# A change to a kernel

A Trainium2 kernel in raw Bass. Each change is traced through the code before it is run; then its result is given, and at the end why.

## The inputs

From the reference program:

~~~python
D_MODEL = 1024
BATCH = 1
SEQ = 256
DEPTH = 2
ATTN_WIDTH = D_MODEL // 2
RNN_WIDTH = D_MODEL - ATTN_WIDTH
DIFF_HEAD_DIM = 64
N_DIFF_HEADS = ATTN_WIDTH // (2 * DIFF_HEAD_DIM)
V_HEAD_DIM = 2 * DIFF_HEAD_DIM
ROT_DIM = DIFF_HEAD_DIM // 4
ROPE_THETA = 500000.0
LRU_BLOCK = 64
N_LRU_BLOCKS = RNN_WIDTH // LRU_BLOCK
CONV_WIDTH = 4
LRU_C = 8.0
D_FF = 4 * D_MODEL
PLE_DIM = 256
Q_BLOCK = 128
EPS = 1e-6
IN_WIDTH = 3 * ATTN_WIDTH + 2 * RNN_WIDTH
DEPTH_2 = 4
N_MIXERS = 3
N_A = (DEPTH_2 + 2) // 3
N_B = (DEPTH_2 + 1) // 3
N_C = DEPTH_2 // 3
N_HEADS = 16
HEAD_DIM = D_MODEL // N_HEADS
D_FF_2 = ((8 * D_MODEL // 3 + 127) // 128) * 128
ROT_DIM_2 = HEAD_DIM // 4
NEG = -1e30
MOBA_BLOCK = 256
MOBA_TOPK = 3
MOBA_Q_CHUNK = 32
MLA_Q_RANK = 384
MLA_KV_RANK = 256
MLA_NOPE = 64
MLA_ROPE = 32
MLA_V = 64
MLA_IN = MLA_Q_RANK + MLA_KV_RANK + MLA_ROPE
_drawn_inputs = setup_inputs
def setup_inputs(seed=0):
    out = dict(first_inputs(seed))
    for name, value in second_inputs(seed + 1).items():
        if name != "x":
            out[name + "_2"] = value
    return out
def setup_inputs(seed=0):
    import zlib
    import numpy as np
    out = dict(_drawn_inputs(seed))
    spreads = {}
    factors = {'lam_q': 3.231,
     'b_gate_a': 8.0,
     'b_gate_x': 8.0,
     'g_ple': 6.744,
     'norm_ffn1_2': 4.065,
     'norm_ffn2_2': 4.866,
     'mla_q_norm_2': 8.0,
     'mla_kv_norm_2': 8.0,
     'final_norm_2': 2.783}
    for name, (base, spread) in spreads.items():
        noise = np.random.default_rng([zlib.crc32(name.encode()), seed]).standard_normal(out[name].shape)
        drawn = base * np.exp(spread * noise) if base else spread * noise
        out[name] = __import__('jax').numpy.asarray(drawn.astype(out[name].dtype))
    for name, factor in factors.items():
        out[name] = (out[name] * factor).astype(out[name].dtype)
    return out
~~~

## The kernel

This version passes the check below. Parts that the changes do not touch are left out, as marked.

~~~python
import math
from contextlib import ExitStack
import numpy as np
import concourse.bass as bass
from concourse import mybir
P = 128
SEQ, D = 256, 1024
TT = SEQ // P
KT = D // P
CH = 2048
RAW, SPLIT = 6, 3
HALF = CH // 2
# ... lines 13 to 17 left out
HEADS, HD = 16, 64
# ... lines 19 to 24 left out
THETA = 500000.0
MIXERS = ["stick", "moba", "mla", "stick"]
CAUSAL = P + SEQ
CHUNKS_MIX_A, CHUNKS_PLE = 14, 5
CHUNKS_MLP, CHUNKS_FFN = 2 * PAIRS_A, 3 * PAIRS_B
CHUNKS_MIX_B = {"stick": 16, "moba": 16, "mla": 12}
N_CHUNKS = (DEPTH_A * (CHUNKS_MIX_A + CHUNKS_MLP + CHUNKS_PLE)
            + DEPTH_B * 2 * CHUNKS_FFN + sum(CHUNKS_MIX_B[m] for m in MIXERS))
assert N_CHUNKS % RAW == 0
# ... lines 34 to 41 stand in the diff
        self.known, self.take = known, take
        self.sems, self.count, self.marks = {}, {}, {}
# ... lines 44 to 48 left out
    def sig(self, name, key, by=1):
        sem = self.sem(name)
        self.count[name] += by
        assert (name, key) not in self.marks, (name, key)
        self.marks[name, key] = self.count[name]
        return sem, by
    def when(self, name, key):
        return self.sem(name), 1 if self.known is None else self.known[name, key]
# ... lines 57 to 69 left out
def write(nc, known, stream, x, pT, positions, gains, gains_T, lam_qk, lru_cols, gates, consts, out):
# ... lines 71 to 74 left out
    with ctx:
        def sb(name, shape, dt=f32):
            return ctx.enter_context(nc.sbuf_tensor(name, shape, dt))
        S = Signals(known, lambda name: ctx.enter_context(nc.semaphore(name)))
        sig, when = S.sig, S.when
# ... lines 80 to 87 left out
        gain = sb("gain", [P, D])
# ... lines 89 to 91 left out
        cst = sb("cst", [P, C_END])
# ... lines 93 to 95 left out
        bfc = sb("bfc", [P, 3, P], bf16)
        tri_r = sb("tri_r", [P, P], f32r)
# ... lines 98 to 104 stand in the diff
            n = int(np.prod(shape))
            v = big[:, at:at + n]
            if len(shape) == 2:
                return v.rearrange("p (a b) -> p a b", a=shape[0])
            if len(shape) == 3:
                return v.rearrange("p (a b c) -> p a b c", a=shape[0], b=shape[1])
            return v
        f_act, f_hid, f_gate, f_up, f_bg, f_bu, f_sum = [cut(512 * i, 512) for i in range(7)]
        def two(ap):
            return ap.rearrange("p (a t) -> p a t", a=2)
        hid = cat[:, 0:6, :, :].rearrange("p (s f) a t -> p s f a t", s=3)
        a_q, a_k = cut(0, 4, SEQ), cut(1024, 4, SEQ)
        a_v = cut(2048, TT, 512)
        a_gr, a_xc, a_r, a_i, a_a, a_th = [cut(3072 + 1024 * i, 4, SEQ) for i in range(6)]
        a_x = cut(9216, 4, SEQ + 3)
        a_bd = xn[:, 0, :].rearrange("p (m f) -> p m f", m=8)
        a_o = cut(5120, TT, 512)
        a_dump = cut(7168, 8, P)
        rb_cos, rb_sin = a_x[:, 0, 3:3 + SEQ], diag
# ... lines 124 to 131 stand in the diff
        att_T = flat_xn[:, 4 * CAUSAL:4 * CAUSAL + 512]
        keep_lo = cat[:, 6:8, :, :].rearrange("p k a t -> p (k a t)")[:, 0:2 * CAUSAL].rearrange("p (a b) -> p a b", a=2)
# ... lines 134 to 146 left out
        def split_hi(act, c, j=0, i=0):
# ... lines 148 to 153 left out
            act.activation(w_hi[:, k % SPLIT, :], raw[:, k % RAW, :], ACT.Copy).then_inc(hi_done, 1)
        def split_lo(dve, c, j=0, i=0):
            k = c + j
            if isinstance(i, int) and k + RAW * i >= N_CHUNKS:
                return
            dve.wait_ge(hi_done, k + 1 + RAW * i)
            dve.tensor_tensor(w_lo[:, k % SPLIT, :], raw[:, k % RAW, :], w_hi[:, k % SPLIT, :],
                              ALU.subtract).then_inc(lo_done, 1)
        def half_hi(act, j):
            act.wait_ge(*(when("half_in", 0) if j == 0 else (raw_full[0], 16)))
            p = slice(j * HALF, (j + 1) * HALF)
            act.activation(w_hi[:, 0, p], raw[:, 0, p], ACT.Copy).then_inc(*(sig("half_hi", 0) if j == 0 else (hi_done, 1)))
# ... lines 166 to 175 left out
        def used(eng, k, i=0):
            eng.wait_ge(chunk_used, k + 1 + RAW * i)
        def columns_by_steps(pe, c, dst, tiles, kts, width, i=0, src=None, m=P, after=None):
# ... lines 179 to 187 left out
            for f, kt in order:
                at = kt * width + f * m
# ... lines 190 to 203 left out
        def rows(pe, c, dst, src, kts, n, start, stop, i=0, view=None, acc_done=None, after=None, before_last=None,
                 between=None, by_tile=False):
# ... lines 206 to 270 left out
        def factor_act(act, n):
            for t in range(TT):
                h_ready(act, n, t, 0)
                h_ready(act, n, t, 1)
                to = xn[:, t, :] if n != BRIDGE + 1 else cut(4096 + D * t, D)
                act.activation(to, h[:, t, :], ACT.Square, accum_out=ss[:, t:t + 1]).then_inc(*sig("sumsq", (n, t)))
# ... lines 277 to 285 left out
        def spread_act(act, n, kind):
            if kind not in ("mlp", "ple", "end"):
                act.wait_ge(*when("spread", n))
                act.activation(rb, acc[:, 3, 0:SEQ] if kind == "ffn" else tb[:, 3, 0:SEQ], ACT.Copy).then_inc(*sig("rb", n))
        def spread(pe, n, to=tb[:, 3, 0:SEQ]):
            pe.wait_ge(*when("diag", n))
            pe.matmul(to, every, diag, start=True, stop=True).then_inc(*sig("spread", n))
        def newton(dve, root, mean, a, b, out_, key):
# ... lines 294 to 296 left out
            dve.tensor_tensor(b, a, a, ALU.mult).then_inc(*sig("own", (key, "sq")))
            dve.wait_ge(*when("own", (key, "sq")))
            dve.tensor_tensor(b, b, mean, ALU.mult).then_inc(*sig("own", (key, "xm")))
            dve.wait_ge(*when("own", (key, "xm")))
            dve.tensor_scalar(b, b, -0.5, 1.5, ALU.mult, ALU.add).then_inc(*sig("own", (key, "nt")))
            dve.wait_ge(*when("own", (key, "nt")))
            dve.tensor_tensor(out_, b, a, ALU.mult).then_inc(*sig("own", (key, "rstd")))
# ... lines 304 to 313 left out
        def factor_dve(dve, n, kind):
            if n == BRIDGE + 1:
                for t in range(TT):
                    dve.wait_ge(*when("sumsq", (n, t)))
                dve.tensor_scalar(ms, ss, 1.0 / D, EPS, ALU.mult, ALU.add).then_inc(*sig("meansq", BRIDGE))
                newton(dve, rms, ms, r0, r1, first_rstd, BRIDGE)
                dve.tensor_tensor(r2, first_rstd, first_rstd, ALU.mult).then_inc(*sig("own", "bridge0"))
# ... lines 321 to 323 left out
                dve.tensor_tensor(ss2, ss2, r2, ALU.mult).then_inc(*sig("own", "bridge1"))
                dve.wait_ge(*when("own", "bridge1"))
                dve.tensor_scalar(ms, ss2, 1.0 / D, EPS, ALU.mult, ALU.add).then_inc(*sig("meansq", n))
                newton(dve, rms, ms, r0, r1, rstd, n)
                dve.tensor_tensor(rstd, rstd, first_rstd, ALU.mult).then_inc(*sig("own", "bridge2"))
                dve.wait_ge(*when("own", "bridge2"))
            else:
                for t in range(TT):
                    dve.wait_ge(*when("sumsq", (n, t)))
                dve.tensor_scalar(ms, ss, 1.0 / D, EPS, ALU.mult, ALU.add).then_inc(*sig("meansq", n))
                newton(dve, rms, ms, r0, r1, rstd, n)
            if kind == "mlp":
                dve.tensor_tensor(row_scale, rstd, rstd, ALU.mult).then_inc(*sig("own", (n, "scale")))
                dve.wait_ge(*when("own", (n, "scale")))
            if kind == "ffn":
                dve.tensor_scalar(row_scale, rstd, 0.5, None, ALU.mult).then_inc(*sig("own", (n, "scale")))
# ... lines 340 to 348 left out
        def by_rb(dve, dst, src, n, first, factor=None):
# ... lines 350 to 364 left out
        def residual(dve, n, c_last, scale=None):
            for nn in range(2):
                for t in range(TT):
# ... lines 368 to 374 left out
                    dve.scalar_tensor_tensor(hv, acc[:, 2 * t + nn, :], 1.0 if scale is None else scale[:, t:t + 1], hv,
                                             ALU.mult, ALU.add).then_inc(*sig("h_new", (n + 1, t, nn)))
        def repeat(eng, turns, last_phase, body, at=0):
            apart = 1 if last_phase else 0
# ... lines 379 to 385 left out
        def up_high(pe, c, bank, f, kt, first, last):
            at = kt * SEQ + f * P
            return pe.matmul(bank, w_hi[:, c % SPLIT, at:at + P], xT[:, kt, :, :].rearrange("p a t -> p (a t)"),
                             start=first, stop=last)
        def up_low(pe, c, bank, f, kt, last):
            at = kt * SEQ + f * P
# ... lines 392 to 418 left out
        def mlp_pe(pe, l, c, n):
            base = HT[("mlp", l)]
            up(pe, c, UP_FIRST, after=x_ready(pe, n))
            def turn(i, first=False):
# ... lines 423 to 472 left out
        def ffn_pe(pe, f, c, n):
# ... lines 474 to 478 left out
            def turn(i, first=False):
# ... lines 480 to 496 left out
        def ffn_act(act, f, c, n):
# ... lines 498 to 521 left out
            def turn(i):
# ... lines 523 to 531 left out
        def ffn_dve(dve, f, c, n):
            base, bg, bb = HT[("ffn", f)], BG[("ffn", f)], BB[("ffn", f)]
            def gate_sum(k, j, i=0):
                used(dve, c + j, i)
                dve.wait_ge(hid_b, bb + 1 + 2 * k + 4 * i)
                dve.tensor_tensor(two(f_sum), up_part(k or None, 0, 0), two(f_bg), ALU.add).then_inc(hid_p, 1)
            def gate(k, i=0):
# ... lines 539 to 541 left out
                by_rb(dve, two(f_gate), two(f_sum), n, k == 0).then_inc(hid_u, 1)
            def up_sum(k, j, i=0):
                used(dve, c + j, i)
                dve.wait_ge(hid_b, bb + 2 + 2 * k + 4 * i)
                dve.tensor_tensor(two(f_up), up_part(k, 1, 0), two(f_bu), ALU.add).then_inc(hid_v, 1)
# ... lines 547 to 566 left out
            def turn(i):
# ... lines 568 to 585 left out
        def end_dve(dve, n, c_last):
            dve.wait_ge(*when("gain_in", END))
            def add(t, nn):
# ... lines 589 to 593 left out
                dve.scalar_tensor_tensor(hv, acc[:, 2 * t + nn, :], row_scale[:, t:t + 1], hv,
                                         ALU.mult, ALU.add).then_inc(*sig("h_new", (END, t, nn)))
            def mean(t):
                dve.wait_ge(*when("sumsq", (END, t)))
                dve.tensor_tensor(e_ss[:, 4 + t:5 + t], e_ss[:, 2 * t:2 * t + 1], e_ss[:, 2 * t + 1:2 * t + 2],
                                  ALU.add).then_inc(*sig("own", ("end", t)))
                dve.wait_ge(*when("own", ("end", t)))
                dve.tensor_scalar(e_ms[:, t:t + 1], e_ss[:, 4 + t:5 + t], 1.0 / D, EPS, ALU.mult,
                                  ALU.add).then_inc(*sig("meansq", (END, t)))
# ... lines 603 to 616 left out
        def end_act(act):
            def square(t, nn):
                h_ready(act, END, t, nn)
                part = slice(nn * 512, (nn + 1) * 512)
# ... lines 621 to 632 left out
            for t in range(TT):
                act.wait_ge(*when("end_rstd", t))
                act.wait_ge(*when("end_gained", (t, 1 - t)))
                part = slice(0, D) if t == 0 else slice(0, 512)
                act.activation(xn[:, t, part], xn[:, t, part], ACT.Copy, scale=e_rstd[:, t:t + 1])\
                   .then_inc(*sig("normed", (t, 1)))
        def end_pool(pool):
            pool.wait_ge(*when("gain_in", END))
            for t in range(TT):
                for nn in range(2 - t):
                    part = slice(nn * 512, (nn + 1) * 512)
                    h_ready(pool, END, t, nn)
                    pool.tensor_tensor(xn[:, t, part], h[:, t, part], gain[:, part], ALU.mult).then_inc(*sig("end_gained", (t, nn)))
        HT, BG, BB = {}, {}, {}
        at = [0, 0, 0]
        for kind, l, c, n in PHASES:
# ... lines 649 to 662 left out
        def ple_act(act, l, c, n):
            act.wait_ge(*when("p_in", l))
            act.activation(cat[:, 6:8, 0, :], p_in, ACT.Copy).then_inc(*sig("p_hi", l))
# ... lines 666 to 678 left out
        def ple_dve(dve, l, c, n):
# ... lines 680 to 683 left out
            for nn in range(2):
                for t in range(TT):
# ... lines 686 to 691 left out
                    dve.tensor_tensor(g, tb[:, 2 * nn + t, :], g, ALU.mult).then_inc(*sig("own", ("ple", l, t, nn)))
                    dve.wait_ge(*when("own", ("ple", l, t, nn)))
                    dve.tensor_tensor(hv, hv, g, ALU.add).then_inc(*sig("h_new", (following(n), t, nn)))
# ... lines 695 to 697 left out
        def heads_out(pe, i, m, v, w):
            g, at = m // 2, SEQ * (m % 2)
# ... lines 700 to 710 left out
        def cat_hi(act, i, g):
            act.wait_ge(*when("head_out", (i, 2 * g + 1)))
            act.activation(cat[:, 2 * g:2 * g + 2, 0, :], two(acc[:, head_bank(g), :]), ACT.Copy).then_inc(*sig("cat_hi", (i, g)))
# ... lines 714 to 746 left out
        def out_dve(dve, n, c):
            def add(t, nn):
                hv = h[:, t, nn * 512:(nn + 1) * 512]
                dve.tensor_tensor(hv, acc_tn(t, nn), hv, ALU.add).then_inc(*sig("h_new", (n + 1, t, nn)))
# ... lines 751 to 759 left out
            add(1, 1)
# ... lines 761 to 763 left out
        def plan(turned, per_step, ahead):
            seq = []
# ... lines 766 to 772 stand in the diff
            for p in range(HEADS // 2 + 1):
                units = rest[per_step * p:per_step * (p + 1)] + [("block", k) for k in BLOCKS[p]]
                n = -(-len(units) // 3)
                steps.append([units[0:n], units[n:2 * n], units[2 * n:]])
            return first, steps
        PLAN = {"moba": plan(True, 24, 6), "stick": plan(False, 22, 6)}
        def q_or_k(e):
            b = b_k if e % 3 == 1 else b_q
            return b[:, 2 * (e // 3):2 * (e // 3) + 2, :].rearrange("p a t -> p (a t)")
        def fed_bank(e):
            return acc[:, (2, 0, 1)[e] if e < 3 else (2, 0)[(e - 3) % 2], :]
        def fed_taken(eng, kind, i, e):
            if e % 3 == 2:
                eng.wait_ge(*when("v_out", (i, e // 3)))
            else:
                eng.wait_ge(*when("turned" if kind == "moba" else "taken", (i, e)))
        class Feed:
# ... lines 790 to 807 left out
            def product(self, e, u, after=None):
                pe, i = self.pe, self.i
                if u == 0:
                    if e >= 3:
                        fed_taken(pe, self.kind, i, e - 3 if e < 5 else e - 2)
                    if e % 3 == 2:
                        self.at = self.v_by_steps(e)
                    else:
                        o = fed_bank(e)
                        self.at = columns_by_steps(pe, self.c + e, lambda f: o[:, f * SEQ:(f + 1) * SEQ],
                                                   2, KT, SEQ, after=after)
# ... lines 819 to 828 stand in the diff
                if k == 0 or OUT_EARLY[k - 1][0] != j:
                    pe.wait_ge(lo_done, c + j + 1)
# ... lines 831 to 836 left out
                    last.then_inc(chunk_used, 1)
            def bank_ready(self, t):
# ... lines 839 to 847 stand in the diff
                    if u == 8:
                        spread(self.pe, n)
# ... lines 850 to 881 stand in the diff
            used(act, c + e)
            g = e // 3
            for t in range(TT):
                last = act.activation(b_v[:, t, g * SEQ:(g + 1) * SEQ], fed_bank(e)[:, t * SEQ:(t + 1) * SEQ], ACT.Copy,
                                      scale=rstd[:, t:t + 1])
            last.then_inc(*sig("v_out", (i, g)))
        def feed_act(act, kind, i, c, c_out, units):
            for unit in units:
# ... lines 890 to 898 stand in the diff
            for unit in units:
                if unit[0] == "product" and unit[2] == UNITS - 1:
                    if unit[1] % 3 != 2 and kind == "stick":
# ... lines 902 to 918 stand in the diff
        def qkv_dve(dve, kind, i, c, n):
# ... lines 920 to 932 stand in the diff
            return lambda hd: buf[HD * (hd % 2):HD * (hd % 2 + 1), hd // 2, :]
# ... lines 934 to 969 left out
        def softmax_act(act, i, scale, p_T, joined, behind, behind_cat=None):
            for p in range(N_PAIRS + 1):
# ... lines 972 to 982 left out
                if p < N_PAIRS:
                    act.wait_ge(*when("top", (i, p)))
                    for u in range(2):
                        hd, dst = 2 * p + u, probs[:, 2 * (p % 2) + u, :]
# ... lines 987 to 1003 left out
                    dve.tensor_reduce(mx[:, pair, 1], tb[:, 0:2, P:CAUSAL], AX.X, ALU.max).then_inc(*sig("own", ("mx", i, p)))
# ... lines 1005 to 1021 left out
        def moba_pe(pe, i, c, n):
            feed = Feed(pe, "moba", i, c, c + FED)
            feed.begin(n)
            def qk_ready(p):
                if p % 2 == 0:
                    pe.wait_ge(*when("turned", (i, 3 * (p // 2) + 1)))
# ... lines 1028 to 1090 left out
        def stick_act(act, i, c, n):
# ... lines 1092 to 1096 left out
            for p in range(N_PAIRS + 1):
# ... lines 1098 to 1114 left out
                if p < N_PAIRS:
                    act.wait_ge(*when("keeps", (i, p)))
                    act.activation(keep_hi[:, :, :], s_l[p % 2], ACT.Copy).then_inc(*sig("keeps_hi", (i, p)))
# ... lines 1118 to 1122 left out
        def stick_dve(dve, i, c, n):
# ... lines 1124 to 1128 left out
            for p in range(N_PAIRS + 1):
                if p < N_PAIRS:
# ... lines 1131 to 1134 left out
                    dve.scalar_tensor_tensor(L, z_banks(p), 0.0, e, ALU.max, ALU.add).then_inc(*sig("own", ("l", i, p)))
# ... lines 1136 to 1170 left out
        for k_, unit in enumerate(LAT_UNITS):
# ... lines 1172 to 1253 left out
        def lat_act(act, i, c, units):
            for unit in units:
# ... lines 1256 to 1264 left out
                if unit[0] == "v":
# ... lines 1266 to 1272 left out
                    act.activation(m_v[:, t, g * 512:(g + 1) * 512], lat_bank(unit), ACT.Copy).then_inc(*sig("v_out", (i, g, t)))
# ... lines 1274 to 1303 left out
        def mla_pe(pe, i, c, n):
# ... lines 1305 to 1310 left out
            for u, _ in enumerate(columns_by_steps(pe, c + 2, lambda f: acc[:, 1, f * SEQ:(f + 1) * SEQ], 2, KT, SEQ)):
                if u == 1:
                    lat_spread(pe, i, 0)
                if u == 8:
                    pe.wait_ge(*when("rb", n))
                    pe.wait_ge(*when("kr_terms", i))
                    pe.matmul(tb[:, 3, 0:SEQ], fold, kr_buf, start=True, stop=True).then_inc(*sig("kr_sum", i))
# ... lines 1318 to 1334 left out
        def mla_act(act, i, c, n):
# ... lines 1336 to 1346 left out
            act.activation(kv_rb, tb[:, 2, 0:SEQ], ACT.Copy).then_inc(*sig("kv_rb", i))
# ... lines 1348 to 1368 left out
        def mla_dve(dve, i, c, n):
            rstd2 = s8[0][:, 0:2]
            def stats(k):
# ... lines 1372 to 1374 left out
                dve.tensor_tensor(raw_ss, tb[:, k, 0:2], rstd2, ALU.mult).then_inc(*sig("own", ("lat_ss", i, k)))
                dve.wait_ge(*when("own", ("lat_ss", i, k)))
                dve.tensor_scalar(s8[1][:, two_], raw_ss, -1.0 / LAT_W[k], EPS, ALU.mult, ALU.add).then_inc(*sig("lat_ms", (i, k)))
                newton(dve, s8[2][:, two_], s8[1][:, two_], s8[3][:, two_], s8[4][:, two_], s8[5][:, two_], ("mla", i, k))
                dve.tensor_tensor(rk, s8[5][:, two_], rstd, ALU.mult).then_inc(*sig("own", ("lat_rk", i, k)))
# ... lines 1380 to 1387 left out
            dve.tensor_tensor(rstd2, rstd, rstd, ALU.mult).then_inc(*sig("own", ("rstd2", i)))
# ... lines 1389 to 1425 left out
        X0, X1, G0, Q0, K0, G1, Q1, K1, V0, V1, Y0, Y1, O0, O1 = range(CHUNKS_MIX_A)
        A_DST = {X0: a_x, X1: a_x, G0: a_gr, G1: a_gr, Q0: a_q, Q1: a_q, K0: a_k, K1: a_k}
        A_BANK = {X0: tb[:, 0, :], X1: tb[:, 1, :], G0: tb[:, 2, :], Q0: tb[:, 3, :], K0: acc[:, 0, :], G1: acc[:, 1, :],
                  Q1: acc[:, 0, :], K1: acc[:, 1, :], V0: acc[:, 2, :], V1: acc[:, 3, :]}
        A_HEADS = 4
        def a_dst(j):
            half_ = 2 if j in (X1, G1, Q1, K1) else 0
            at_ = 3 if j in (X0, X1) else 0
            return A_DST[j][:, half_:half_ + 2, at_:at_ + SEQ]
# ... lines 1435 to 1440 left out
        def mix_a_pe(pe, l, c, n):
            def product(j, between={}, after=None):
                o = A_BANK[j]
                for u, _ in enumerate(columns_by_steps(pe, c + j, lambda f: o[:, f * SEQ:(f + 1) * SEQ], 2, KT, SEQ, after=after)):
                    if u in between:
                        between[u]()
            def value(j, between={}):
# ... lines 1448 to 1457 stand in the diff
                    pe.matmul(tb[:, u, 0:P], q[u][:, 0:P], k[u][:, 0:P], start=True, stop=True)
# ... lines 1459 to 1492 left out
            product(X0, after=x_ready(pe, n))
            product(X1)
# ... lines 1495 to 1501 stand in the diff
                last = pe.matmul(r_bank(g) if g < 4 else i_bank(g - 4), a_bd[:, g, :], a_xc[:, g % 4, :], start=True, stop=True)
# ... lines 1503 to 1509 stand in the diff
                pe.wait_ge(*when("masks", 0))
            pe.wait_ge(*when("turned", ("a", l, Q0)))
            pe.wait_ge(*when("turned", ("a", l, K0)))
            scores(0)
            product(Q1)
            pe.wait_ge(*when("exps", ("a", l, 0)))
            scores(1)
# ... lines 1517 to 1524 stand in the diff
            scores(2)
            head(0)
            turn_weights(1)
            value(V1)
# ... lines 1529 to 1540 left out
            out_rows(O0, {4: lambda: flip_heads(1)})
            pe.wait_ge(*when("cat_lo", ("a", l, 1)))
# ... lines 1543 to 1551 stand in the diff
                    act.wait_ge(*when("flipped", ("a", l, hd - 2)))
                for u in range(2):
                    m, dst = 2 * hd + u, probs[:, 2 * (hd % 2) + u, :]
                    act.activation(dst[:, 0:P], tb[:, u, 0:P], ACT.Exp, bias=nmx[:, m, 0:1], scale=HD ** -0.5,
                                   accum_out=sm[:, m, 0:1])
                    last = act.activation(dst[:, P:CAUSAL], tb[:, u, P:CAUSAL], ACT.Exp, bias=nmx[:, m, 1:2],
                                          scale=HD ** -0.5, accum_out=sm[:, m, 1:2])
                last.then_inc(*sig("exps", ("a", l, hd)))
            def flip_copy(hd):
# ... lines 1561 to 1563 left out
                act.activation(att_T[:, 0:CAUSAL], tb[:, 2, 0:CAUSAL], ACT.Copy).then_inc(*sig("flip_out", ("a", l, hd)))
# ... lines 1565 to 1581 left out
            def cat_high(g):
                act.wait_ge(*when("o_T", (l, g)))
                act.activation(cat[:, 2 * g:2 * g + 2, 0, :], two(tb[:, g, :]), ACT.Copy, scale=par[:, L_SUB:L_END])\
# ... lines 1585 to 1587 left out
            spread_act(act, n, "mix_a")
            split_hi(act, c, X1 + SPLIT)
# ... lines 1590 to 1599 stand in the diff
                               bias=par[:, L_BA + t:L_BA + t + 1]).then_inc(*sig("own_act", ("r", l, t)))
            act.wait_ge(*when("gates", (l, 1)))
# ... lines 1602 to 1611 left out
            act.activation(a_r[:, :, :], a_a[:, :, :], ACT.Square).then_inc(*sig("decay", l))
            exps(0)
# ... lines 1614 to 1625 stand in the diff
            values(V0)
            split_hi(act, c, V0 + SPLIT)
            flip_copy(1)
            exps(2)
            for g in range(2):
                act.wait_ge(*when("lru_y", (l, g)))
                act.activation(cat[:, 4 + 2 * g:6 + 2 * g, 0, :], a_gr[:, 2 * g:2 * g + 2, :], ACT.Copy).then_inc(*sig("y_hi", (l, g)))
# ... lines 1633 to 1648 left out
        def mix_a_dve(dve, l, c, n):
            par = lru_par[:, l, :]
            def take(j):
# ... lines 1652 to 1664 stand in the diff
                    src = a_x[:, t, k_:k_ + SEQ]
                    w = par[:, L_CONV + 4 * k_ + t:L_CONV + 4 * k_ + t + 1]
                    if k_ == 0:
                        ins = dve.tensor_scalar(a_xc[:, t, :], src, w, par[:, L_CONVB + t:L_CONVB + t + 1], ALU.mult, ALU.add)
# ... lines 1669 to 1672 left out
            def stats(hd):
# ... lines 1674 to 1676 left out
                dve.tensor_reduce(mx[:, pair, 1], tb[:, 0:2, P:CAUSAL], AX.X, ALU.max).then_inc(*sig("own", ("mx", "a", l, hd)))
                dve.wait_ge(*when("own", ("mx", "a", l, hd)))
                dve.tensor_scalar(nmx[:, pair, :], mx[:, pair, :], -(HD ** -0.5), None, ALU.mult).then_inc(*sig("top", ("a", l, hd)))
            def weights(hd):
# ... lines 1681 to 1688 left out
                dve.scalar_tensor_tensor(p1[:, P:CAUSAL], p1[:, P:CAUSAL], cf[:, 1:2], p0[:, P:CAUSAL], ALU.mult,
                                         ALU.add).then_inc(*sig("weights", ("a", l, hd)))
# ... lines 1691 to 1696 left out
            def sub_mean(g):
# ... lines 1698 to 1700 left out
                dve.tensor_scalar(s8[0][:, four], s8[2][:, four], 1.0 / P, EPS, ALU.mult, ALU.add).then_inc(*sig("o_ms", (l, g)))
# ... lines 1702 to 1726 left out
            dve.tensor_tensor(rb_sin, rb, ropeA[:, 1, :], ALU.mult).then_inc(*sig("own", ("tables", l)))
# ... lines 1728 to 1735 left out
            dve.tensor_tensor(a_i[:, :, :], a_i[:, :, :], a_xc[:, :, :], ALU.mult).then_inc(*sig("own", ("ix", l)))
# ... lines 1737 to 1739 left out
            dve.scalar_tensor_tensor(a_th[:, :, :], a_r[:, :, :], 1.0, a_th[:, :, :], ALU.add, ALU.mult).then_inc(*sig("lru_m", l))
# ... lines 1741 to 1745 left out
            dve.tensor_tensor(a_i[:, :, :], a_i[:, :, :], a_th[:, :, :], ALU.mult).then_inc(*sig("own", ("b", l)))
# ... lines 1747 to 1759 left out
            for g in range(2):
                part = slice(2 * g, 2 * g + 2)
                dve.tensor_tensor(a_gr[:, part, :], a_gr[:, part, :], a_xc[:, part, :], ALU.mult).then_inc(*sig("lru_y", (l, g)))
            weights(2)
            for g in range(2):
                part = slice(2 * g, 2 * g + 2)
# ... lines 1766 to 1784 left out
        def start_act(act):
# ... lines 1786 to 1793 left out
            act.activation(ropeA[:, 0, :], cut(1536, SEQ), ACT.Sin).then_inc(*sig("sines", 0))
        def in_turn(dve, part):
            steps = [0]
            def own(ins):
                steps[0] += 1
                ins.then_inc(*sig("own", (part, steps[0])))
                dve.wait_ge(*when("own", (part, steps[0])))
            return own
        def start_dots(dve):
# ... lines 1803 to 1808 left out
            dve.tensor_reduce(dots, prod.rearrange("p (a d) -> p a d", a=4), AX.X, ALU.add).then_inc(*sig("dots", 0))
# ... lines 1810 to 1825 left out
        def start_angles(dve):
            own = in_turn(dve, "angles")
            dve.wait_ge(*when("places_in", 0))
            dve.wait_ge(*when("ident_in", 0))
            ang, turns, angc, tmp = cut(1024, SEQ), cut(1280, SEQ), cut(1536, SEQ), cut(1792, SEQ)
# ... lines 1831 to 1842 left out
            dve.tensor_scalar(angc, tmp, -1.0, math.pi / 2, ALU.mult, ALU.add).then_inc(*sig("angle", 0))
# ... lines 1844 to 1848 left out
        hi_done, lo_done, chunk_used = S.sem("hi_done"), S.sem("lo_done"), S.sem("chunk_used")
        hid_t, hid_u, hid_v, hid_g, hid_hi, hid_lo, hid_p, hid_b = [
            S.sem(n_) for n_ in ("hid_t", "hid_u", "hid_v", "hid_g", "hid_hi", "hid_lo", "hid_p", "hid_b")]
        block = ctx.enter_context(nc.Block())
        @block.sync
        def _(sp):
            xv = x.rearrange("(t p) d -> p t d", p=P)
            for t in range(TT):
                sp.dma_start(h[:, t, :], xv[:, t, :]).then_inc(*sig(f"x_in{t}", 0, 16))
            def load(k, row):
# ... lines 1859 to 1865 stand in the diff
                for k in range(RAW):
                    sp.wait_ge(lo_done, k + 1 + RAW * i)
                    load(k, i * RAW + (RAW + k))
            for t in range(TT):
                sp.wait_ge(*when("normed", (t, 1)))
                if t:
                    sp.wait_ge(*when("end_half", 0))
                sp.dma_start(out[t * P:(t + 1) * P, :], xn[:, t, :]).then_inc(*sig("stored", t, 16))
            sp.wait_ge(*when("stored", TT - 1))
        @block.gpsimd
        def _(pool):
# ... lines 1877 to 1880 left out
            pool.dma_start(cut(0, 512), lam_qk.partition_broadcast(P)).then_inc(*sig("start_in", 1, 16))
            for kind, l, c, n in PHASES:
# ... lines 1883 to 1885 left out
                if n == BRIDGE + 1:
                    pool.wait_ge(*when("gain_in", BRIDGE))
                    pool.wait_ge(*when("h_new", (n, 1, 1)))
                    for t in range(TT):
                        pool.wait_ge(*when("h_new", (n, t, 1)))
                        pool.tensor_tensor(xn[:, t, :], h[:, t, :], gain[:, :], ALU.mult).then_inc(*sig("gained", t))
# ... lines 1892 to 1895 left out
                if kind == "ple":
                    pool.wait_ge(*when("h_new", (n - 1, 1, 1)))
                    pool.dma_start(p_in, pT[l, :, :, :]).then_inc(*sig("p_in", l, 16))
                    if l == DEPTH_A - 1:
                        pool.dma_start(gain[:, :], gains[0, :].partition_broadcast(P)).then_inc(*sig("gain_in", BRIDGE, 16))
                if kind == "mla":
# ... lines 1902 to 1907 left out
                    pool.dma_start(gain[:, :], gains[1, :].partition_broadcast(P)).then_inc(*sig("gain_in", N_NORMS - 1, 16))
# ... lines 1909 to 1911 left out
        def _(pe):
            last_kind = None
            pe.wait_ge(*when("ident_in", 0))
            for kind, l, c, n in PHASES[:-1]:
                norm_pe(pe, n, last_kind)
                MIX[kind][0](pe, l, c, n)
# ... lines 1918 to 1924 stand in the diff
            act.wait_ge(*when("gain_T_in", 0))
# ... lines 1926 to 1949 left out
        def _(dve):
            dve.wait_ge(*when("x_in0", 0))
            for t in range(TT):
                dve.wait_ge(*when(f"x_in{t}", 0))
                for half_ in range(2):
                    dve.nop().then_inc(*sig("h_new", (0, t, half_)))
            last_kind = None
            for kind, l, c, n in PHASES:
                if n == 0:
# ... lines 1959 to 1968 left out
                    dve.wait_ge(*when("const_in", 0))
# ... lines 1970 to 1972 left out
                    dve.tensor_copy(bfc[:, 2, :], cst[:, C_STRNEG:C_STRNEG + P]).then_inc(*sig("masks", 0))
# ... lines 1974 to 1999 left out
def constants():
# ... lines 2001 to 2012 stand in the diff
    c[:, C_STRICT:C_STRICT + P] = k < m
    c[:, C_CAUSNEG:C_CAUSNEG + P] = NEG * (m > k)
    c[:, C_STRNEG:C_STRNEG + P] = NEG * (k >= m)
    pos = np.arange(SEQ, dtype=np.float32)
    r = HD // 4
    inv = np.float32(THETA) ** (-np.arange(0, r, 2, dtype=np.float32) / np.float32(r))
    ang = pos[None, :] * inv[:, None]
# ... lines 2020 to 2029 stand in the diff
    c[HD:, C_TURN:C_TURN + SEQ] = np.concatenate([np.cos(ang), np.cos(ang), -np.sin(ang), np.sin(ang)])
    return c
def column_chunks(w, width=SEQ):
# ... lines 2033 to 2038 stand in the diff
    v = w.reshape(2, 4, P, 2, 512)
    return [v[k, :, :, n, :].transpose(1, 0, 2).reshape(P, 4 * 512) for n in range(2) for k in range(2)]
def lay_stream(a):
    out = []
    def woven(ups, downs):
        out.extend(u[0] for u in ups)
        for k in range(1, len(downs)):
            out.extend(u[k] for u in ups)
# ... lines 2047 to 2053 stand in the diff
        woven([column_chunks(a["w_mlp_in"][l])], row_chunks(a["w_mlp_out"][l]))
        out.extend(row_chunks(a["w_ple_gate"][l]))
        out.extend(row_chunks(a["w_ple_proj"][l]))
    def swiglu(f, i):
        gu = a[f + "_w_gate_up_2"][i]
        woven([column_chunks(gu[:, :D_FF_B]), column_chunks(gu[:, D_FF_B:])], row_chunks(a[f + "_w_down_2"][i]))
    for i in range(DEPTH_B):
        swiglu("ffn1", i)
        kind = MIXERS[i]
        if kind == "mla":
# ... lines 2064 to 2069 left out
            uq = np.concatenate([uq, uq[..., HD:][..., swap]], -1).transpose(1, 2, 0, 3).reshape(P, 3, CH)
            up_q = [uq[:, j] for j in range(3)]
            ukv = a["mla_w_ukv_2"][0].reshape(MLA_KVR, HEADS, 2, HD).transpose(0, 2, 1, 3)
            up_kv = [row_chunks(ukv[:, :, 8 * g:8 * g + 8, :].reshape(MLA_KVR, D))[0] for g in range(2)]
            out.extend([up_kv[0], up_q[0], up_q[1], up_kv[1], up_q[2]])
            out.extend(block_chunks(a["mla_w_o_2"][0]))
# ... lines 2076 to 2082 stand in the diff
        swiglu("ffn2", i)
    assert len(out) == N_CHUNKS, len(out)
    return np.stack(out)
# ... lines 2086 to 2131 left out
~~~

## The check

Each version is built for the chip and then run in the instruction-level simulator with its race detector on. The run must end, and the outputs must be finite and agree with the reference within bounds. A version can fail by a data race, a semaphore race, a deadlock, NaN or inf, wrong values, a read of memory that it has not written, or a refusal by the build. The simulator fills memory that was never written with NaN and refuses most reads of bytes that still belong to an earlier tile.

## Change 1, to the kernel above

~~~diff
--- before.py
+++ after.py
@@ -34,8 +34,8 @@
 BRIDGE = 3 * DEPTH_A
 N_NORMS = 3 * DEPTH_A + 1 + 3 * DEPTH_B + 1
 C_ID, C_FREQ = 0, P
-C_ROT, C_FOLD, C_TRI, C_ALL, C_STRICT, C_CAUSNEG, C_STRNEG = [P + 1 + i * P for i in range(7)]
-C_COSM, C_SINM, C_TURN, C_END = [8 * P + 1 + i * SEQ for i in range(4)]
+C_FOLD, C_TRI, C_ALL, C_STRICT, C_CAUSNEG, C_STRNEG = [P + 1 + i * P for i in range(6)]
+C_COSM, C_SINM, C_TURN, C_END = [7 * P + 1 + i * SEQ for i in range(4)]
 L_CONV, L_CONVB, L_BA, L_BX, L_LAM, L_SUB, L_END = 0, 16, 20, 24, 28, 32, 33
 class Signals:
     def __init__(self, known, take):
@@ -98,7 +98,7 @@
         keep_hi = sb("keep_hi", [P, 2, CAUSAL], f32r)
         acc = ctx.enter_context(nc.psum_tensor("acc", [P, 4, 512], f32))
         tb = ctx.enter_context(nc.psum_tensor("tb", [P, 4, 512], f32))
-        ident, rot, fold = cst[:, C_ID:C_ID + P], cst[:, C_ROT:C_ROT + P], cst[:, C_FOLD:C_FOLD + P]
+        ident, fold = cst[:, C_ID:C_ID + P], cst[:, C_FOLD:C_FOLD + P]
         tri, every, strict = cst[:, C_TRI:C_TRI + P], cst[:, C_ALL:C_ALL + P], cst[:, C_STRICT:C_STRICT + P]
         ident_b, causal_b, strict_b = bfc[:, 0, :], bfc[:, 1, :], bfc[:, 2, :]
         def cut(at, *shape):
@@ -124,8 +124,8 @@
         b_q, b_k, b_v = cut(0, KT, SEQ), cut(2048, KT, SEQ), cut(4096, TT, D)
         s_l, s_w = [[cut(6144 + 1536 * i + 768 * j, 2, CAUSAL) for j in range(2)] for i in range(2)]
         m_q, m_k, m_v = cut(0, HEADS, SEQ), cut(4096, HEADS, SEQ), cut(8192, TT, D)
-        rot_a = cut(9216, 512)
         p_in = cut(4096, 2, SEQ)
+        partner = [gain[:, 512 * j:512 * j + 512] for j in range(2)]
         m_pT = [cut(6144 + 2 * CAUSAL * i, 2, CAUSAL) for i in range(2)]
         flat_xn = xn[:, :, :].rearrange("p a b -> p (a b)")
         probs = flat_xn[:, 0:4 * CAUSAL].rearrange("p (s c) -> p s c", s=4)
@@ -766,7 +766,7 @@
             for e in range(3, FED):
                 for u in range(UNITS):
                     if turned and u == 4 and (e - 1) % 3 != 2:
-                        seq.append(("rotate", e - 1))
+                        seq.append(("turn", e - 1))
                     seq.append(("product", e, u))
             first, rest = seq[:ahead], seq[ahead:]
             steps = []
@@ -819,10 +819,6 @@
                 next(self.at, None)
                 if u == UNITS - 1:
                     next(self.at, None)
-            def rotate(self, e):
-                self.pe.wait_ge(*when("copied", (self.i, e)))
-                self.pe.matmul(fed_bank(e), rot, q_or_k(e), start=True, stop=True)\
-                    .then_inc(*sig("rotated", (self.i, e)))
             def block(self, k):
                 pe, i, c = self.pe, self.i, self.c_out
                 j, t, kt = OUT_EARLY[k]
@@ -839,9 +835,9 @@
                 fed_taken(self.pe, self.kind, self.i, 10 + t)
             def run(self, units):
                 for unit in units:
-                    {"product": self.product, "rotate": self.rotate, "block": self.block}[unit[0]](*unit[1:])
+                    if unit[0] != "turn":
+                        {"product": self.product, "block": self.block}[unit[0]](*unit[1:])
             def begin(self, n):
-                turned = self.kind == "moba"
                 for u in range(UNITS):
                     self.product(0, u, x_ready(self.pe, n))
                 for u in range(UNITS):
@@ -850,32 +846,36 @@
                     self.product(1, u)
                 self.pe.wait_ge(*when("rb", n))
                 for u in range(UNITS):
-                    if turned and u in (4, 14):
-                        self.rotate(u // 14)
                     self.product(2, u)
                 self.run(self.first)
             def some(self, p, part):
                 self.run(self.steps[p][part])
+        def shift(act, dst, bank, done):
+            for a in range(0, P, HD):
+                for to, of in ((a, a + HD // 2), (a + HD // 2, a)):
+                    last = act.activation(dst[to:to + HD // 2, :], bank[of:of + HD // 2, :], ACT.Copy)
+            last.then_inc(*sig("shifted", done))
         def take_dve(dve, kind, i, c, n, e):
             used(dve, c + e)
             by_rb(dve, two(q_or_k(e)), two(fed_bank(e)), n, e == 0,
                   HD ** -0.5 if (kind, e % 3) == ("stick", 0) else None).then_inc(*sig("taken", (i, e)))
-        def copy_act(act, i, c, e):
+        def shift_act(act, i, c, e):
             used(act, c + e)
-            act.activation(q_or_k(e), fed_bank(e), ACT.Copy).then_inc(*sig("copied", (i, e)))
+            if e >= 3:
+                act.wait_ge(*when("turned", (i, e - 3)))
+            shift(act, partner[e % 3], fed_bank(e), (i, e))
         def turn_tables(dve, i, n):
             dve.wait_ge(*when("rb", n))
             dve.tensor_tensor(ropeA[:, 0, :], rb, cst[:, C_COSM:C_COSM + SEQ], ALU.mult)
             dve.tensor_tensor(ropeA[:, 1, :], rb, cst[:, C_SINM:C_SINM + SEQ], ALU.mult).then_inc(*sig("own", ("tables", "b", i)))
             dve.wait_ge(*when("own", ("tables", "b", i)))
-        def turn_dve(dve, i, e):
-            b, r = two(q_or_k(e)), two(rot_a)
+        def turn_dve(dve, i, c, e):
+            b, r = two(q_or_k(e)), two(partner[e % 3])
             cos, sin = [ropeA[:, j, :].unsqueeze(1).to_broadcast([P, 2, SEQ]) for j in range(2)]
-            dve.wait_ge(*when("rotated", (i, e)))
-            if e:
-                dve.wait_ge(*when("turned", (i, e - (1 if e % 3 == 1 else 2))))
-            dve.tensor_tensor(r, two(fed_bank(e)), sin, ALU.mult)
-            dve.tensor_tensor(b, b, cos, ALU.mult).then_inc(*sig("own", ("turn", i, e)))
+            used(dve, c + e)
+            dve.tensor_tensor(b, two(fed_bank(e)), cos, ALU.mult)
+            dve.wait_ge(*when("shifted", (i, e)))
+            dve.tensor_tensor(r, r, sin, ALU.mult).then_inc(*sig("own", ("turn", i, e)))
             dve.wait_ge(*when("own", ("turn", i, e)))
             dve.tensor_tensor(b, b, r, ALU.add).then_inc(*sig("turned", (i, e)))
         def v_take(act, i, c, e):
@@ -890,9 +890,9 @@
                 if unit[0] == "product" and unit[2] == UNITS - 1:
                     if unit[1] % 3 == 2:
                         v_take(act, i, c, unit[1])
-                    elif kind == "moba":
-                        copy_act(act, i, c, unit[1])
                     split_hi(act, c, unit[1] + SPLIT)
+                    if kind == "moba" and unit[1] % 3 != 2:
+                        shift_act(act, i, c, unit[1])
                 if unit == ("block", 7):
                     split_hi(act, c_out, SPLIT)
         def feed_dve(dve, kind, i, c, c_out, n, units):
@@ -902,17 +902,17 @@
                         take_dve(dve, kind, i, c, n, unit[1])
                     if not (kind == "moba" and unit[1] == FED - 1):
                         split_lo(dve, c, unit[1] + SPLIT)
-                if unit[0] == "rotate":
-                    turn_dve(dve, i, unit[1])
+                if unit[0] == "turn":
+                    turn_dve(dve, i, c, unit[1])
                 if unit == ("block", 7):
                     split_lo(dve, c_out, SPLIT)
         def qkv_act(act, kind, i, c, n):
-            if kind == "moba":
-                copy_act(act, i, c, 0)
             split_hi(act, c, SPLIT)
             if kind == "moba":
-                copy_act(act, i, c, 1)
+                shift_act(act, i, c, 0)
             split_hi(act, c, 1 + SPLIT)
+            if kind == "moba":
+                shift_act(act, i, c, 1)
             v_take(act, i, c, 2)
             split_hi(act, c, 2 + SPLIT)
             feed_act(act, kind, i, c, c + FED, PLAN[kind][0])
@@ -920,13 +920,14 @@
             if kind == "moba":
                 turn_tables(dve, i, n)
                 split_lo(dve, c, SPLIT)
-                turn_dve(dve, i, 0)
-                turn_dve(dve, i, 1)
+                turn_dve(dve, i, c, 0)
+                split_lo(dve, c, 1 + SPLIT)
+                turn_dve(dve, i, c, 1)
             else:
                 take_dve(dve, kind, i, c, n, 0)
                 split_lo(dve, c, SPLIT)
                 take_dve(dve, kind, i, c, n, 1)
-            split_lo(dve, c, 1 + SPLIT)
+                split_lo(dve, c, 1 + SPLIT)
             split_lo(dve, c, 2 + SPLIT)
             feed_dve(dve, kind, i, c, c + FED, n, PLAN[kind][0])
         def of_head(buf):
@@ -1448,10 +1449,6 @@
                 o = A_BANK[j]
                 rows(pe, c + j, lambda t, nn: o[:, t * SEQ:(t + 1) * SEQ], lambda kt: xT[:, kt, :, :], KT, 1, True, True,
                      view=half, between=between)
-            def rotate(j):
-                pe.wait_ge(*when("a_raw", (l, j)))
-                pe.matmul(A_BANK[j], rot, a_dst(j).rearrange("p a t -> p (a t)"), start=True, stop=True)\
-                  .then_inc(*sig("rotated", ("a", l, j)))
             def scores(hd):
                 q, k = [[b[HD * u:HD * u + HD, hd, :] for u in range(2)] for b in (a_q, a_k)]
                 for u in range(2):
@@ -1495,7 +1492,7 @@
             product(G0, {8 if l == 0 else 2: lambda: spread(pe, n)})
             pe.wait_ge(*when("rb", n))
             product(Q0)
-            product(K0, {7: lambda: rotate(Q0)})
+            product(K0)
             pe.wait_ge(*when("conv", (l, 3)))
             pe.wait_ge(*when("gates_in", l))
             for g in range(8):
@@ -1503,7 +1500,6 @@
                 if g == 3:
                     last.then_inc(*sig("gates", (l, 0)))
             last.then_inc(*sig("gates", (l, 1)))
-            rotate(K0)
             product(G1)
             pe.wait_ge(*when("gate_sig", l))
             if l == 0:
@@ -1517,8 +1513,8 @@
             pe.wait_ge(*when("a_taken", (l, G0)))
             turn_weights(0)
             pe.wait_ge(*when("a_taken", (l, G1)))
-            product(K1, {3: lambda: rotate(Q1)})
-            value(V0, {4: lambda: rotate(K1)})
+            product(K1)
+            value(V0)
             pe.wait_ge(*when("exps", ("a", l, 1)))
             pe.wait_ge(*when("turned", ("a", l, Q1)))
             pe.wait_ge(*when("turned", ("a", l, K1)))
@@ -1543,9 +1539,11 @@
             out_rows(O1, acc_done=c + O1, before_last=flip_lower(pe, n))
         def mix_a_act(act, l, c, n):
             par = lru_par[:, l, :]
-            def raw_copy(j):
+            def apart(j):
                 used(act, c + j)
-                act.activation(a_dst(j), two(A_BANK[j]), ACT.Copy).then_inc(*sig("a_raw", (l, j)))
+                if j in (Q1, K1):
+                    act.wait_ge(*when("turned", ("a", l, Q0 if j == Q1 else K0)))
+                shift(act, partner[j in (K0, K1)], A_BANK[j], ("a", l, j))
             def exps(hd):
                 act.wait_ge(*when("top", ("a", l, hd)))
                 if hd >= 2:
@@ -1590,10 +1588,10 @@
             if l == 0:
                 start_act(act)
             split_hi(act, c, G0 + SPLIT)
-            raw_copy(Q0)
             split_hi(act, c, Q0 + SPLIT)
-            raw_copy(K0)
+            apart(Q0)
             split_hi(act, c, K0 + SPLIT)
+            apart(K0)
             act.wait_ge(*when("gates", (l, 0)))
             for t in range(4):
                 act.activation(a_r[:, t, :], r_bank(t), ACT.Sigmoid,
@@ -1614,12 +1612,12 @@
             split_hi(act, c, G1 + SPLIT)
             act.wait_ge(*when("lru_m", l))
             act.activation(a_th[:, :, :], a_th[:, :, :], ACT.Sqrt).then_inc(*sig("lru_root", l))
-            raw_copy(Q1)
+            apart(Q1)
             act.wait_ge(*when("a_taken", (l, G0)))
             act.wait_ge(*when("a_taken", (l, G1)))
             act.activation(a_gr[:, :, :], a_gr[:, :, :], ACT.Gelu_apprx_tanh).then_inc(*sig("lru_gelu", l))
             exps(1)
-            raw_copy(K1)
+            apart(K1)
             split_hi(act, c, Q1 + SPLIT)
             flip_copy(0)
             split_hi(act, c, K1 + SPLIT)
@@ -1652,13 +1650,14 @@
                 used(dve, c + j)
                 by_rb(dve, a_dst(j), two(A_BANK[j]), n, j == X0).then_inc(*sig("a_taken", (l, j)))
             def turn(j):
-                b, bank = a_dst(j), two(A_BANK[j])
-                dve.wait_ge(*when("rotated", ("a", l, j)))
-                dve.tensor_tensor(bank, bank, rb_sin.unsqueeze(1).to_broadcast([P, 2, SEQ]), ALU.mult)
-                dve.tensor_tensor(b, b, rb_cos.unsqueeze(1).to_broadcast([P, 2, SEQ]),
+                b, r = a_dst(j), two(partner[j in (K0, K1)])
+                used(dve, c + j)
+                dve.tensor_tensor(b, two(A_BANK[j]), rb_cos.unsqueeze(1).to_broadcast([P, 2, SEQ]), ALU.mult)
+                dve.wait_ge(*when("shifted", ("a", l, j)))
+                dve.tensor_tensor(r, r, rb_sin.unsqueeze(1).to_broadcast([P, 2, SEQ]),
                                   ALU.mult).then_inc(*sig("own", ("turn", "a", l, j)))
                 dve.wait_ge(*when("own", ("turn", "a", l, j)))
-                dve.tensor_tensor(b, b, bank, ALU.add).then_inc(*sig("turned", ("a", l, j)))
+                dve.tensor_tensor(b, b, r, ALU.add).then_inc(*sig("turned", ("a", l, j)))
             def conv(t):
                 dve.wait_ge(*when("a_taken", (l, X0 if t < 2 else X1)))
                 for k_ in range(4):
@@ -1859,7 +1858,7 @@
                 sp.dma_start(raw[:, k, :], stream[row, :, :]).then_inc(raw_full[k], 16)
             sp.dma_start(raw[:, 0, HALF:CH], stream[0, :, HALF:CH]).then_inc(raw_full[0], 16)
             load(1, 1)
-            sp.dma_start(cst[:, C_ROT:C_END], consts[:, C_ROT:C_END]).then_inc(*sig("const_in", 0, 16))
+            sp.dma_start(cst[:, C_FOLD:C_END], consts[:, C_FOLD:C_END]).then_inc(*sig("const_in", 0, 16))
             for k in range(2, RAW):
                 load(k, k)
             with sp.Fori(0, N_CHUNKS // RAW - 1) as i:
@@ -1918,7 +1917,7 @@
                 last_kind = kind
         @block.scalar
         def _(act):
-            act.dma_start(cst[:, 0:C_ROT], consts[:, 0:C_ROT]).then_inc(*sig("ident_in", 0, 16))
+            act.dma_start(cst[:, 0:C_FOLD], consts[:, 0:C_FOLD]).then_inc(*sig("ident_in", 0, 16))
             act.dma_start(raw[:, 0, 0:HALF], stream[0, :, 0:HALF]).then_inc(*sig("half_in", 0, 16))
             act.dma_start(gain_T[:, :, :], gains_T).then_inc(*sig("gain_T_in", 0, 16))
             act.preload_act_table_set("sqrt_and_others")
@@ -2001,12 +2000,6 @@
     c = np.zeros((P, C_END), np.float32)
     k, m = np.arange(P)[:, None], np.arange(P)[None, :]
     c[:, C_ID:C_ID + P] = k == m
-    half_ = HD // 8
-    for h0 in (0, HD):
-        for j in range(half_):
-            a = h0 + j
-            c[a + half_, C_ROT + a] = -1.0
-            c[a, C_ROT + a + half_] = 1.0
     c[:, C_FOLD:C_FOLD + P] = (k >= HD) & (m >= HD) & (k % MLA_ROPE == m % MLA_ROPE)
     c[:, C_TRI:C_TRI + P] = -1.0 * (k >= m)
     c[:, C_ALL:C_ALL + P] = -1.0
@@ -2020,10 +2013,10 @@
     c[:, C_COSM:C_COSM + SEQ] = 1.0
     for f in (0, HD):
         for half_ in range(2):
-            rows_ = slice(f + half_ * (r // 2), f + (half_ + 1) * (r // 2))
+            rows_ = slice(f + half_ * (HD // 2), f + half_ * (HD // 2) + r // 2)
             c[rows_, C_COSM:C_COSM + SEQ] = np.cos(ang)
-            c[rows_, C_SINM:C_SINM + SEQ] = np.sin(ang)
-            c[rows_, C_FREQ] = inv
+            c[rows_, C_SINM:C_SINM + SEQ] = np.sin(ang) if half_ else -np.sin(ang)
+            c[rows_, C_FREQ] = inv if half_ else -inv
     inv = np.float32(THETA) ** (-np.arange(0, MLA_ROPE, 2, dtype=np.float32) / np.float32(MLA_ROPE))
     ang = pos[None, :] * inv[:, None]
     c[:HD, C_TURN:C_TURN + SEQ] = 1.0
@@ -2033,6 +2026,10 @@
     kt = w.shape[0] // P
     v = w.reshape(kt, P, w.shape[1] // width, width)
     return list(v.transpose(2, 1, 0, 3).reshape(w.shape[1] // width, P, kt * width))
+def partners_apart(w):
+    at, half_ = np.arange(HD), HD // 8
+    at[half_:2 * half_], at[HD // 2:HD // 2 + half_] = at[HD // 2:HD // 2 + half_].copy(), at[half_:2 * half_].copy()
+    return w.reshape(w.shape[0], -1, HD)[:, :, at].reshape(w.shape)
 def row_chunks(w):
     return list(w.reshape(w.shape[0] // (2 * P), 2, P, D).transpose(0, 2, 1, 3).reshape(-1, P, 2 * D))
 def block_chunks(w):
@@ -2047,7 +2044,8 @@
             out.append(downs[k - 1])
         out.append(downs[-1])
     for l in range(DEPTH_A):
-        q, k, v, xr, gr = (column_chunks(a["w_in"][l][:, 512 * j:512 * (j + 1)]) for j in range(5))
+        q, k, v, xr, gr = (a["w_in"][l][:, 512 * j:512 * (j + 1)] for j in range(5))
+        q, k, v, xr, gr = (column_chunks(w) for w in (partners_apart(q), partners_apart(k), v, xr, gr))
         out.extend(xr + [gr[0], q[0], k[0], gr[1], q[1], k[1]] + v)
         w_out = row_chunks(a["w_out"][l])
         out.extend(w_out[2:] + w_out[:2])
@@ -2076,7 +2074,10 @@
         else:
             w = a["sb_w_qkv_2"][i // 3] if kind == "stick" else a["moba_w_qkv_2"][0]
             o = a["sb_w_o_2"][i // 3] if kind == "stick" else a["moba_w_o_2"][0]
-            q, k, v = (column_chunks(w[:, at:at + D]) for at in (0, D, 2 * D))
+            q, k, v = (w[:, at:at + D] for at in (0, D, 2 * D))
+            if kind == "moba":
+                q, k = partners_apart(q), partners_apart(k)
+            q, k, v = (column_chunks(part) for part in (q, k, v))
             for group in zip(q, k, v):
                 out.extend(group)
             out.extend(block_chunks(o))
~~~

### Trace

1. Hunks in order.
- Constants: `C_ROT` goes, leaving six P-wide names and then four names SEQ apart from `7 * P + 1`, the last of them the end mark `C_END`. The `rot` view goes.
- Views: `rot_a` goes. `partner` is two 512-column halves of `gain` ([P, 1024]).
- Plan: the unit "rotate" becomes "turn". `Feed.rotate` goes, and `run` skips "turn".
- `shift`: four ScalarE copies, PSUM bank to `partner`, semaphore `shifted`. `shift_act` replaces `copy_act`.
- `turn_dve`: reads the product bank and `partner`, writes `b_q`/`b_k`.
- `feed_act`, `feed_dve`, `qkv_act`, `qkv_dve`: order of splits and shifts.
- Mixer A: PE rotations go, `raw_copy` becomes `apart`, `turn` is rewritten.
- The two DMA ranges of `cst`, the table rows, `partners_apart`, and the weight stream for A and moba.

2. Constant layout. FOLD = 129, then TRI = 257, ALL = 385, STRICT = 513, CAUSNEG = 641, STRNEG = 769, and COSM = 7*128+1 = 897. STRNEG ends at 897, so nothing overlaps. The DMAs cover `0:C_FOLD` and `C_FOLD:C_END`, so every column still has a writer. C_FREQ = 128 stays in the first part, under `ident_in`, which `start_angles` waits for.

3. Is the permutation the same rotation? HD = 64 and `half_` = 8. `at[8:16]` and `at[32:40]` change places, both right-hand sides being copies. New row 0..7 holds old 0..7, and new row 32..39 holds old 8..15. The old matrix gave out[a] = -x[a+8] and out[a+8] = x[a]. Now row 0..7 receives `-sin` times row 32..39, and row 32..39 receives `+sin` times row 0..7. Slices for f = 0: 0..8 and 32..40; for f = 64: 64..72 and 96..104. Other rows have sin 0 and cos 1. Q and K carry one permutation, so dot products are kept, and V is untouched. The signs agree.

4. Mixer A takes its sign from `c[rows_, C_FREQ] = inv if half_ else -inv`. Sine is odd, so -inv gives -sin. Cosine comes from `angc = -1.0*tmp + pi/2`, which would suit a `tmp` that is an absolute value. The reduction, lines 1831 to 1842, is left out. Whether it handles negative angles cannot be read; nothing printed says that it fails.

5. Operands of `shift`. For a = 0: output 0..31 from bank 32..63, output 32..63 from bank 0..31. For a = 64 the same with 64 and 96. All starts are quadrant starts, and each operand takes its partitions from dim 0. ScalarE may read PSUM and write SBUF. `dst` and `bank` are both [P, 512]. All 128 rows of `partner` are written before `dve.tensor_tensor(r, r, sin, ...)`, which waits on `shifted`. The increment sits on the fourth copy of a strict FIFO engine.

6. `partner` slots in moba. Q uses slot 0 for e = 0, 3, 6, 9; K uses slot 1 for e = 1, 4, 7, 10. `shift_act` waits for `turned (i, e - 3)` from e = 3 on: e = 3 waits for 0, e = 6 for 3, e = 10 for 7. `turned` is on the add that reads `r`, so reuse is ordered. In A, Q1 waits for Q0 and K1 for K0.

7. Who else touches `gain`? The bridge load follows `pool.wait_ge(*when("h_new", (n - 1, 1, 1)))`, the state after the last A mixer, whose turns are complete. Pool reads `gain` for `gained` at the bridge; moba comes an ffn and more later. The waiter for `gained` is in left-out lines. The final load, under `if kind == "mla"`, follows lines 1902 to 1907, also left out. Moba's last read of `partner` needs to precede that DMA, and the wait is not visible. This stays an open risk.

8. Bank reuse. `fed_taken` waits for `turned` in moba. For e = 3 it is 0 (bank 2), e = 4 is 1 (bank 0), e = 5 is 3 (bank 2), e = 6 is 4 (bank 0). `turned` follows both the DVE cos read and, through `shifted`, the ScalarE reads. In A, `product(Q1)` on acc 0 comes after the wait on `turned K0`. Q0's tb 3 was overwritten only after `rb`, when the spread had been read.

9. Do ScalarE and VectorE read one bank at once? `shift_act` waits `used(act, c + e)`, while `turn_dve` waits `used(dve, c + e)` and reads `two(fed_bank(e))` before its wait for `shifted`. Nothing orders these reads; the same holds for `apart` and `turn`. The Trainium skill's PSUM page says that reads against reads on one bank and quadrant collide on silicon. On the chip this is a real hazard. The check is the simulator with its race detector; two reads change no bytes, and whether a read pair is reported is not shown by any printed line. It is the strongest suspicion.

10. Same-engine order on DVE. `b = bank * cos` carries no increment; the next op carries `own`, waited before `b + r`. The DVE queue is in order, so that completion covers the first op too. The sum reads both results after the wait.

11. Deadlock in moba start. ACT: split_hi c+3, shift 0, split_hi c+4, shift 1, `v_take`, split_hi c+5. DVE: tables, split_lo c+3, turn 0 (needs shift 0), split_lo c+4 (needs hi c+4, which follows shift 0), turn 1 (needs shift 1). PE products 0 and 1 need chunks split earlier and no turn, and the `rb` wait for product 2 does not depend on a turn. No cycle. A middle trip: product 5 waits for turned 3, whose unit stands at e = 4, u = 4, after ACT's shift 3 at the end of product 3. The last, turn 10, stands at e = 11, u = 4, with its shift at the end of product 10.

12. Deadlock in A. ACT splits Q1's chunk (Q0 + 3) before `apart(Q0)` and K1's (K0 + 3) before `apart(K0)`. PE passes the gates and G1, then needs `turned` Q0 and K0, which need only ACT's shifts and DVE. `apart(Q1)` stands where `raw_copy(Q1)` stood and also waits for turned Q0, which PE had before product Q1. `exps(1)` precedes `apart(K1)` and needs scores(1), which precede product K1. DVE's call order is left out, but a turn now depends on less PE work than before.

13. Removed signals. `a_raw`, `copied` and `rotated` lose both setters and waiters in the printed lines. `shifted` keys are unique, (i, e) against ("a", l, j), and only ACT increments it.

14. Weighing. Values, slot reuse and waits close. What remains are the unordered ScalarE and VectorE reads of one bank, a hazard of silicon that may or may not be reported, and the unseen order before the mla load of `gain`. The riskiest new access is `shift` into `partner`, closed by `act.wait_ge(*when("turned", (i, e - 3)))`. The forecast is a pass, with a race as the main alternative.

Verdict before the run: it passes the check (chance of passing: 64 in 100).

### Result

The version failed with a data race.

~~~text
PsumBankConflict: PSUM bank conflict (core 0): DVE READ(tb) and the earlier Activation READ(tb) both use PSUM bank 7, partitions 0-31, and nothing orders them: the earlier instruction is Activation instruction #30 and engine DVE is only synchronized with Activation instructions through #27.
Prior Instruction I-10913 : ACT Activation out=[dt.float32@gain_set+32768:[[1024, 32], [1, 512]]] in=[dt.float32@tb_set+1536:[[2048, 32], [1, 512]], 0, 1, 0] func=ActivationFunctionType.Copy 
Current Instruction I-13408 : DVE TensorTensor wait:S[chunk_used]>=4 out=[dt.float32@big_set:[[10256, 128], [1, 512]]] in=[dt.float32@tb_set+1536:[[2048, 128], [1, 512]], dt.float32@big_set+9219:[[10256, 128], [0, 2], [1, 256]]] op=AluOpType.mult 
~~~

## Trying a fix

Step 9 found this. PSUM bank 7 is `tb[:, 3, :]`, Q0's bank: ACT I-10913 is a copy of `shift`, DVE I-13408 the cosine product of `turn`. The `shifted` wait must precede that product, in `turn_dve` too; it is already required there, so only its place changes.

~~~diff
--- before.py
+++ after.py
@@ -874,6 +874,6 @@
             cos, sin = [ropeA[:, j, :].unsqueeze(1).to_broadcast([P, 2, SEQ]) for j in range(2)]
             used(dve, c + e)
+            dve.wait_ge(*when("shifted", (i, e)))
             dve.tensor_tensor(b, two(fed_bank(e)), cos, ALU.mult)
-            dve.wait_ge(*when("shifted", (i, e)))
             dve.tensor_tensor(r, r, sin, ALU.mult).then_inc(*sig("own", ("turn", i, e)))
             dve.wait_ge(*when("own", ("turn", i, e)))
@@ -1653,6 +1653,6 @@
                 b, r = a_dst(j), two(partner[j in (K0, K1)])
                 used(dve, c + j)
+                dve.wait_ge(*when("shifted", ("a", l, j)))
                 dve.tensor_tensor(b, two(A_BANK[j]), rb_cos.unsqueeze(1).to_broadcast([P, 2, SEQ]), ALU.mult)
-                dve.wait_ge(*when("shifted", ("a", l, j)))
                 dve.tensor_tensor(r, r, rb_sin.unsqueeze(1).to_broadcast([P, 2, SEQ]),
                                   ALU.mult).then_inc(*sig("own", ("turn", "a", l, j)))
~~~

`shifted` counts the fourth ScalarE copy, so all four bank reads finish before VectorE reads the bank. No copy waits for the cosine product of its own turn, so the earlier wait closes no cycle, and no count or space changes. The first fault may have hidden another: the `gain` load in the mla branch has no printed wait for moba's turns, and the sign of negative angles rests on left-out lines. A pass is more likely. Chance of passing: 77 in 100.

The patched version passed the check.

The run confirms that the reordered waits remove the reported conflict and that nothing else in the check fails, though the patched version was not run on a chip. The patch cures the fault and gives up the overlap of the cosine product with the four copies of `shift`. The `used` waits left in front are implied by the `shifted` waits. No run tested the hunk in `turn_dve` alone. The printed code shows its need: before it, `turn_dve(dve, i, c, 0)` and `shift_act(act, i, c, 0)` both read `fed_bank(0)` after their `used` waits, and nothing ordered the two reads.

## Why change 1 failed

The rule comes from the Trainium skill's PSUM page and from the message: two engines may not use one bank and quadrant at once, reads against reads included. Before the change PE stood between them: `raw_copy` raised `a_raw`, `rotate` waited for it and raised `rotated`, and `turn` waited for that. A chip can be harmed where the two reads overlap in time: the page measures such reads as `PSUM_COLLISION`, with wrong data in the colliding reads.

The trace in hindsight. Step 9 found the pair, recalled that such reads collide on silicon and called it the strongest suspicion. It left open whether the check reports a read pair, and the message shows that it does.

Step 14 went wrong. It forecast a pass while the pair stood open, and against step 9 it named `shift` into `partner` as the riskiest new access instead of the bank reads.

Step 8 checked when a bank is overwritten, not whether two readers share it. Steps 10 and 11 hold and carry over to the patched version, since the wait only moves ahead of one product. The doubt of step 7 about the later `gain` load concerns code that the patch leaves unchanged, and the patched version passed.

To carry over. When a change removes a PE step that stood between a ScalarE read and a VectorE read of one PSUM bank, check that a semaphore still orders the two reads wherever they share a quadrant. Two reads collide just as a read and a write do.
